# A change to a kernel

A Trainium2 kernel in Tile. Each change is traced through the code before it is run; then its result is given, and at the end why.

## The inputs

From the reference program:

~~~python
D_MODEL = 2048
BATCH = 1
SEQ = 256
DEPTH = 2
HEAD_DIM = 128
ROT_DIM = HEAD_DIM // 4
ROPE_THETA = 500000.0
NORM_EPS = 1e-6
D_FF = 4 * D_MODEL
D_PLE = 256
N_A_LAYERS = DEPTH // 2
N_B_LAYERS = DEPTH - N_A_LAYERS
QBLOCK = 128
NEG_INF = -1e30
FORCE_SCORE = 1e9
TINY = 1e-20
DILATED_GROUPS = ((128, 1), (512, 4), (2048, 16))
HEADS_PER_GROUP_A = D_MODEL // (2 * HEAD_DIM)
NSA_HEADS = D_MODEL // HEAD_DIM
NSA_KV_GROUPS = 4
CMP_LEN = 32
CMP_STRIDE = 16
CMP_HIDDEN = 2 * HEAD_DIM
SLC_LEN = 64
SLC_TOP_N = 16
WIN_LEN = 512
N_NSA_BRANCH = 3
kernel_name = "yoco_dilated_nsa_hybrid"
_drawn_inputs = setup_inputs
def setup_inputs(seed: int = 0) -> dict:
    key = jax.random.key(seed)
    ks = jax.random.split(key, 24)
    f32 = jnp.float32
    def nrm(k, shape, fan_in, scale=1.0):
        return jax.random.normal(k, shape, f32) * (scale * fan_in ** -0.5)
    def gain(k, shape):
        return 1.0 + 0.02 * jax.random.normal(k, shape, f32)
    GA = len(DILATED_GROUPS)
    a_in_cols = 3 * GA * HEADS_PER_GROUP_A * HEAD_DIM
    a_out_rows = HEADS_PER_GROUP_A * HEAD_DIM
    b_q_cols = NSA_HEADS * HEAD_DIM + N_NSA_BRANCH * NSA_HEADS
    kv_cols = 6 * NSA_KV_GROUPS * HEAD_DIM
    return {
        "x": jax.random.normal(ks[0], (BATCH, SEQ, D_MODEL), f32),
        "p": jax.random.normal(ks[1], (DEPTH, BATCH, SEQ, D_PLE), f32),
        "a_w_in": nrm(ks[2], (N_A_LAYERS, D_MODEL, a_in_cols), D_MODEL),
        "a_w_out": nrm(ks[3], (N_A_LAYERS, a_out_rows, D_MODEL), a_out_rows),
        "b_w_qg": nrm(ks[4], (N_B_LAYERS, D_MODEL, b_q_cols), D_MODEL),
        "b_w_out": nrm(ks[5], (N_B_LAYERS, NSA_HEADS * HEAD_DIM, D_MODEL), NSA_HEADS * HEAD_DIM),
        "kv_norm_g": gain(ks[6], (D_MODEL,)),
        "w_kv_shared": nrm(ks[7], (D_MODEL, kv_cols), D_MODEL),
        "cmp_pe_k": 0.1 * jax.random.normal(ks[8], (CMP_LEN, HEAD_DIM), f32),
        "cmp_w1_k": nrm(ks[9], (CMP_LEN * HEAD_DIM, CMP_HIDDEN), CMP_LEN * HEAD_DIM),
        "cmp_w2_k": nrm(ks[10], (CMP_HIDDEN, HEAD_DIM), CMP_HIDDEN, 2.0),
        "cmp_pe_v": 0.1 * jax.random.normal(ks[11], (CMP_LEN, HEAD_DIM), f32),
        "cmp_w1_v": nrm(ks[12], (CMP_LEN * HEAD_DIM, CMP_HIDDEN), CMP_LEN * HEAD_DIM),
        "cmp_w2_v": nrm(ks[13], (CMP_HIDDEN, HEAD_DIM), CMP_HIDDEN, 2.0),
        "attn_norm_g": gain(ks[14], (DEPTH, D_MODEL)),
        "mlp_norm_g": gain(ks[15], (DEPTH, D_MODEL)),
        "mlp_w1": nrm(ks[16], (DEPTH, D_MODEL, D_FF), D_MODEL),
        "mlp_w2": nrm(ks[17], (DEPTH, D_FF, D_MODEL), D_FF, 0.5),
        "ple_norm_g": gain(ks[18], (DEPTH, D_MODEL)),
        "ple_w_gate": nrm(ks[19], (DEPTH, D_MODEL, D_MODEL), D_MODEL),
        "ple_w_proj": nrm(ks[20], (DEPTH, D_PLE, D_MODEL), D_PLE, 0.5),
        "final_norm_g": gain(ks[21], (D_MODEL,)),
    }
def setup_inputs(seed=0):
    import zlib
    import numpy as np
    out = dict(_drawn_inputs(seed))
    spreads = {}
    factors = {'kv_norm_g': 6.148,
     'cmp_pe_k': 4.098,
     'attn_norm_g': 6.448,
     'mlp_norm_g': 3.634,
     'ple_norm_g': 64.0,
     'final_norm_g': 7.596,
     'cmp_pe_v': 8.0}
    for name, (base, spread) in spreads.items():
        noise = np.random.default_rng([zlib.crc32(name.encode()), seed]).standard_normal(out[name].shape)
        drawn = base * np.exp(spread * noise) if base else spread * noise
        out[name] = __import__('jax').numpy.asarray(drawn.astype(out[name].dtype))
    for name, factor in factors.items():
        out[name] = (out[name] * factor).astype(out[name].dtype)
    return out
~~~

## The kernel

This version passes the check below. Parts that the changes do not touch are left out, as marked.

~~~python
import math
from contextlib import ExitStack
import numpy as np
import concourse.bass as bass
import concourse.tile as tile
from concourse import mybir
from concourse._compat import with_exitstack
F32 = mybir.dt.float32
F32R = mybir.dt.float32r
AF = mybir.ActivationFunctionType
ALU = mybir.AluOpType
P = 128
D = 2048
T = 256
KT = D // P
DH = 128
EPS = 1e-6
SCALE = DH ** -0.5
NEG = -1e30
TINY = 1e-20
HA = 8
NGA = 3
HB = 16
GB = 4
# ... lines 25 to 31 stand in the diff
H_BUFS = 20
SPLIT_AHEAD = 3
RAW_BUFS, HI_BUFS, LO_BUFS = 4, 6, 5
G_ATTN, G_MLP, G_PLE, G_KV, G_FIN = 0, 2, 4, 6, 7
def f32(ap):
    return ap.bitcast(F32)
def residues(ap):
    return ap.rearrange("p (n r) -> p r n", r=4)
def lined(ap):
    return ap.rearrange("p (r n) -> p r n", r=4)
class Program:
    def __init__(self):
        self.steps, self.active, self.waiting, self.after = [], [], [], []
    def op(self, fn):
        self.steps.append((None, fn))
    def chunk(self, src, fn, kind="w"):
        self.steps.append(((src, kind), fn))
    def collect(self, fn):
        kept, self.steps = self.steps, []
        fn()
        got, self.steps = self.steps, kept
        return got
    def advance(self):
        started, self.waiting = self.waiting, []
        going = []
        for g in self.active + started:
            try:
                (self.after if next(g) == "tensor" else going).append(g)
            except StopIteration:
                pass
        self.active = going
    def finish_tensor(self):
        after, self.after = self.after, []
        for g in after:
            self.begin(g)
    def until(self, cond):
        for _ in range(100):
            if cond():
                return
            self.advance()
            self.finish_tensor()
        raise RuntimeError("a step waits for what no earlier step makes")
    def begin(self, g):
        try:
            next(g)
            self.active.append(g)
        except StopIteration:
            pass
    def run(self, load, copy, sub):
        units = [u for u, _ in self.steps if u is not None]
        raw, hi, lo = {}, {}, {}
        loaded = at = copied = subbed = 0
        held = {"w": 0, "A": 0}
        for unit, fn in self.steps:
            if unit is None:
                g = fn()
                if g is not None:
# ... lines 89 to 95 stand in the diff
            while loaded < len(units) and loaded <= far:
                src, kind = units[loaded][0], units[loaded][1].replace("F", "w")
                if kind in held:
                    if held[kind] >= {"w": RAW_BUFS, "A": R7_BUFS}[kind]:
                        break
                    held[kind] += 1
                raw[loaded] = load(loaded, src, kind)
                loaded += 1
            def subtract():
                nonlocal subbed
                kind = units[subbed][1]
                lo[subbed] = sub(subbed, raw.pop(subbed), hi[subbed], kind)
                if kind in "wBF":
                    held[{"B": "A", "F": "w"}.get(kind, kind)] -= 1
                subbed += 1
            while copied < loaded and copied <= at + ahead + (ahead > 0):
                kind = units[copied][1]
                if kind in "BC":
                    before = max(n for n in range(copied) if units[n][1] == "DB"["BC".index(kind)])
                    while subbed <= before:
                        subtract()
                hi[copied] = copy(copied, raw[copied], kind)
                copied += 1
            while subbed < copied and subbed <= at + ahead:
                subtract()
            if not starting:
                self.advance()
            self.waiting += fn(hi.pop(at), lo.pop(at)) or []
            self.finish_tensor()
            at += 1
        self.until(lambda: not self.active and not self.waiting)
@with_exitstack
def kernel_body(ctx: ExitStack, tc: tile.TileContext, a: dict, out: bass.AP):
    nc = tc.nc
    ctx.enter_context(tc.manual_schedule())
    prog = Program()
    const = ctx.enter_context(tc.tile_pool(name="const", bufs=1))
    xpool = ctx.enter_context(tc.tile_pool(name="x", bufs=1))
    stat = ctx.enter_context(tc.tile_pool(name="stat", bufs=2))
    tmp = ctx.enter_context(tc.tile_pool(name="tmp", bufs=2))
    xap = ctx.enter_context(tc.tile_pool(name="xa", bufs=KT))
    wpool = ctx.enter_context(tc.tile_pool(name="w", bufs=4))
    pspool = ctx.enter_context(tc.tile_pool(name="ps", bufs=1, space=bass.MemoryType.PSUM))
    cur = {}
    twos = [4]
    def mm(*args, **kw):
        twos[0] = 4
        nc.tensor.matmul(*args, **kw)
    def flip(*args):
        twos[0] = 4
        nc.tensor.transpose(*args)
    def three_twos():
        twos[0] = 3
    def one_two():
        twos[0] = 1
    def open_pool(key):
        es = ExitStack()
        cur[key] = es.enter_context(tc.tile_pool(name=key, reuse_waits="tile", bufs=1))
        cur[key + "/es"] = es
    def close_pool(key):
        cur.pop(key)
        cur.pop(key + "/es").close()
    def bank():
        return pspool.tile([P, 512], F32, tag="mm", name="mm", bufs=4)
    def banks2():
        return pspool.tile([P, 2, 512], F32, tag="at", name="at", bufs=2)
    gains = const.tile([P, 8, KT], F32, name="gains")
    xp = [xpool.tile([P, 2 * T], F32, name=f"x{j}") for j in range(KT // 2)]
    x = [xp[k // 2][:, k % 2 * T:(k % 2 + 1) * T] for k in range(KT)]
# ... lines 165 to 171 stand in the diff
    pair = const.tile([P, 64], F32, name="pair")
    warm = const.tile([P, 1], F32, name="warm")
    nc.scalar.copy(warm, ones[:, :1])
    def load_x(j):
        nc.sync.dma_start(xp[j], a["xT"][:, j * 2 * T:(j + 1) * 2 * T])
    seven = {}
    def load(n, src, kind):
        if kind == "A":
            t = cur["h"].tile([P, 2 * CH], F32, tag="r7", name="r7", bufs=R7_BUFS)
            for i in range(2):
                nc.sync.dma_start(t[:, i * CH:(i + 1) * CH], src[i])
            seven["load"] = t
            return t
        if kind != "w":
            return seven["load"]
        t = wpool.tile([P, CH], F32, tag="raw", name="raw", bufs=RAW_BUFS)
        for c in pieces(n):
            nc.sync.dma_start(t[:, c], src[:, c])
        if n < KT // 2 - 1:
            load_x(n + 1)
        return t
    def pieces(n):
        return [slice(0, CH // 2), slice(CH // 2, CH)] if n == 0 else [slice(0, CH)]
    def part_of(t, kind):
        if kind == "A":
            return t[:, 512:1536]
        if kind == "D":
            return t[:, 1536:]
        return seven["T"]
    def slabs():
        return [next(seven["slabs"]) for _ in range(2)]
    def copy(n, t, kind):
        if kind == "F":
            hi = slabs()
            for i in range(2):
                nc.scalar.copy(hi[i], t[:, i * 512:(i + 1) * 512])
            return hi
        hi = wpool.tile([P, CH], F32R, tag="hi", name="whi", bufs=HI_BUFS)
        if kind != "w":
            src = part_of(t, kind)
# ... lines 212 to 218 stand in the diff
        return hi
    def sub(n, t, hi, kind):
        if kind == "F":
            lo = slabs()
            for i in range(2):
                nc.vector.tensor_sub(lo[i], t[:, i * 512:(i + 1) * 512], f32(hi[i]))
            return lo
        lo = wpool.tile([P, CH], F32R, tag="lo", name="wlo", bufs=LO_BUFS)
        if kind != "w":
            src = part_of(t, kind)
            w = src.shape[1]
            nc.vector.tensor_sub(lo[:, :w], src, f32(hi)[:, :w])
            if kind == "D":
                s = seven["T"] = cur["h"].tile([P, CH], F32, tag="T", name="T", bufs=1)
                b11_22 = t.rearrange("p (a b c) -> p a b c", a=2, b=2)[:, :, 1, :]
                nc.vector.tensor_add(s.rearrange("p (a c) -> p a c", a=2), b11_22,
                                     t[:, None, :512].to_broadcast([P, 2, 512]))
            if kind == "B":
                s = seven["T"]
                nc.vector.tensor_add(s[:, :512], s[:, :512], t[:, 1536:])
# ... lines 239 to 244 stand in the diff
        def __init__(self):
            self.acc, self.n, self.done, self.r = None, 0, 0, None
        def square(self, k, eng=None):
            s = stat.tile([P, T], F32, tag="acc", name="acc") if self.n == 0 else \
                tmp.tile([P, T], F32, tag="sq", name="sq", bufs=3)
            if self.n == 0:
                self.acc = s
            if eng is None:
                nc.scalar.activation(s, x[k], AF.Square)
            else:
                eng.tensor_mul(s, x[k], x[k])
            self.n += 1
            return s
        def add(self, s, eng=None):
            if s is not self.acc:
                (eng or nc.vector).tensor_add(self.acc, self.acc, s)
            self.done += 1
        def column(self, parts):
            ps = banks2()[:, 0, :] if parity[0] else bank()
            for j in range(2):
                for i, p in enumerate(parts):
                    mm(ps[:, j:j + 1], p[:, j * P:(j + 1) * P], ones[:, :1],
                                     start=i == 0, stop=i == len(parts) - 1)
            three_twos()
            return ps
        def root(self, ps):
            self.v, self.z = (stat.tile([P, 2], F32, tag=n, name=n) for n in ("sv", "sz"))
            nc.vector.tensor_scalar(self.v, ps[:, :2], 1.0 / D, EPS, op0=ALU.mult, op1=ALU.add)
            nc.scalar.activation(self.z, self.v, AF.Sqrt)
        def invert(self):
            v, z = self.v, self.z
            y, r = (stat.tile([P, 2], F32, tag=n, name=n) for n in ("sy", "col"))
            nc.vector.reciprocal(y, z)
            nc.vector.tensor_mul(z, y, y)
# ... lines 279 to 287 left out
        def factor(self, roped=False):
            while self.done < KT:
                yield
            yield "tensor"
            ps = self.column([self.acc])
            yield
            self.root(ps)
            yield
            self.invert()
            yield "tensor"
            rp = self.spread(ps)
            yield
            r = stat.tile([P, T], F32, tag="sr", name="sr", bufs=1)
            nc.scalar.copy(r, rp)
            if roped:
                yield
                self.rc = stat.tile([P, T], F32, tag="rc", name="rc", bufs=1)
                self.rs = stat.tile([32, T], F32, tag="rs", name="rs", bufs=1)
                inner, table = (lined, residues) if roped == "residues" else (lined, lined)
                nc.vector.tensor_mul(inner(self.rs), inner(r[:32, :]), table(ropeS))
                nc.vector.tensor_copy(self.rc, r)
                nc.vector.tensor_mul(inner(self.rc[:32, :]), inner(r[:32, :]), table(ropeC))
            self.r = r
        @property
        def rb(self):
            return self.r
    def split_hi(k, gi):
        t = xap.tile([P, 2 * T], F32R, tag="xa", name="xa")
        nc.scalar.activation(t[:, :T], x[k], AF.Identity, scale=gains[:, gi, k:k + 1])
        return t
    def split_lo(t, k, gi):
        nc.vector.scalar_tensor_tensor(t[:, T:], x[k], gains[:, gi, k:k + 1], f32(t[:, :T]),
                                       op0=ALU.mult, op1=ALU.subtract)
    def split_residues(k, gi, to):
        t = xap.tile([P, 2 * T], F32R, tag="xa", name="xa")
# ... lines 323 to 328 stand in the diff
    def split_x(k, gi, to):
        t = split_hi(k, gi)
        yield
        split_lo(t, k, gi)
        to[k] = t
    def renorm(k, gi, to, norm):
        t = split_hi(k, gi)
        s = norm.square(k)
        yield
        split_lo(t, k, gi)
        to[k] = t
        norm.add(s)
    def have(acts, k):
        prog.until(lambda: acts[k] is not None)
        return acts[k]
    def mm_tiles(hi, lo, tiles):
        n = 0
        while n < len(tiles):
            by = 2 if n < 2 * twos[0] else 1
            for ps, col, rhs, first, _ in tiles[n:n + by]:
                nc.tensor.matmul(ps, hi[:, col:col + P], rhs, start=first, stop=False)
            for ps, col, rhs, _, last in tiles[n:n + by]:
                nc.tensor.matmul(ps[:, :T], lo[:, col:col + P], rhs[:, :T], start=False, stop=last)
            n += by
        twos[0] = 0
    def three(ps, hi, lo, col, rhs, first, last):
        mm(ps, hi[:, col:col + P], rhs[:, :T], start=first, stop=False)
        mm(ps, hi[:, col:col + P], rhs[:, T:], start=False, stop=False)
        mm(ps, lo[:, col:col + P], rhs[:, :T], start=False, stop=last)
    def sum_halves(ps):
        s = tmp.tile([P, T], F32, tag="es", name="es", bufs=4)
        nc.scalar.copy(s, ps[:, :T])
        t = tmp.tile([P, T], F32, tag="et", name="et", bufs=7)
        nc.vector.tensor_add(t, ps[:, T:], s)
        return t
    parity = [0]
    def four_banks():
# ... lines 366 to 368 left out
        return [p[:, i, :] for p in (banks2(), banks2()) for i in range(2)]
    def delayed(g, n):
        for _ in range(n):
            yield
        yield from g
    def quad(src, nk, acts, done, hooks=None, single_ring=False, late=False):
        st = []
        for c in range(nk // 2):
# ... lines 377 to 389 left out
            for fn in (hooks or {}).get(c, ()):
                prog.op(fn)
    def single(src, acts, done, mid=(), ring=bank, one_half=False):
        st = []
        for c in range(2):
            def step(hi, lo, c=c):
# ... lines 396 to 400 left out
                if one_half:
                    for ps, col, rhs, first, end in tiles:
                        three(ps[:, :T], hi, lo, col, rhs, first, end)
# ... lines 404 to 410 left out
    def token_major(src, acts, done, hooks=None, ring=bank):
        st = []
        for c in range(KT // 2):
            def step(hi, lo, c=c):
                if c == 0:
                    if ring is bank:
                        st.extend([bank(), bank()])
                    else:
                        b = banks2()
# ... lines 420 to 431 left out
            for fn in (hooks or {}).get(c, ()):
                prog.op(fn)
    def to_head(ps, norm, dst, roped, mark, late=0):
# ... lines 435 to 447 left out
            nc.vector.tensor_mul(sh, sh, norm.rs)
            nc.vector.tensor_add(dst[:32, :], dst[:32, :], sh)
        mark()
    def split_to(dst, src):
        nc.scalar.copy(dst[:, :T], src)
        yield
        nc.vector.tensor_sub(dst[:, T:], src, f32(dst[:, :T]))
    def add_to_x(k, ps):
        nc.vector.tensor_add(x[k], ps[:, :T], x[k])
        nc.vector.tensor_add(x[k], ps[:, T:], x[k])
    def new_x():
        return [None] * KT
    def out_proj(src, nk, oT, gi, to, norm, hooks, single_ring):
        for q in range(4):
            def done(f, ps, q=q):
                add_to_x(4 * q + f, ps)
                yield
                yield from renorm(4 * q + f, gi, to, norm)
            quad(lambda c, q=q: src[q * (nk // 2) + c], nk, oT, done, hooks if q == 0 else None,
                 single_ring and q == 0, "twos" if nk == HA else True)
            if q == 0 and single_ring:
                prog.op(lambda: parity.__setitem__(0, 1))
        if nk == HA:
            prog.op(one_two)
    def mlp(layer, xg, norm, to, norm2, pg):
        h = [None] * (4 * KT)
        kept, forms, acc = {}, {}, []
        def halves(ps):
            s = cur["h"].tile([P, 2 * T], F32, tag="ew", name="ew", bufs=3)
            nc.scalar.copy(s, ps)
            return s
        opened = [0]
        def mono():
            opened[0] += 1
# ... lines 482 to 488 stand in the diff
                t = tmp.tile([P, T], F32, tag="et", name="et", bufs=7)
                nc.vector.tensor_add(t, s[:, :T], s[:, T:])
            else:
                t = sum_halves(ps)
            yield
            while norm.r is None:
                yield
            nc.vector.scalar_tensor_tensor(t, t, 0.0, norm.rb, op0=ALU.max, op1=ALU.mult)
            yield
            nc.scalar.activation(t, t, AF.Square)
            ht = cur["h"].tile([P, 2 * T], F32R, tag="h", name="h", bufs=H_BUFS)
            yield from split_to(ht, t)
            h[k] = ht
            kept[k] = t
            if k % 2 == 0:
                return
            yield
            one, two = kept.pop(k - 1), kept.pop(k)
            a11, a21, a12, a22 = one[:, :P], one[:, P:], two[:, :P], two[:, P:]
            s = cur["h"].tile([P, 2 * T], F32, tag="ew", name="ew", bufs=3)
            d1, s2, s3, s4 = (s[:, i * P:(i + 1) * P] for i in range(4))
            nc.vector.tensor_sub(d1, a21, a22)
            nc.vector.tensor_sub(s3, a11, a21)
            nc.vector.tensor_sub(s2, d1, a11)
            nc.vector.tensor_add(s4, a12, s2)
            yield
            sh = cur["h"].tile([P, 2 * T], F32R, tag="fh", name="fh", bufs=5)
            nc.scalar.copy(sh, s)
            yield
            sl = cur["h"].tile([P, 2 * T], F32R, tag="fl", name="fl", bufs=5)
            nc.vector.tensor_sub(sl, s, f32(sh))
            forms[k // 2] = sh, sl
        def seven_products(j, which):
            def put(i, act, hi, lo, col):
                ah, al = act
                wh, wl = hi[:, col:col + 512], lo[:, col:col + 512]
                ps = acc[(2, 3, 4, 5, 6, 1, 7)[i]]
# ... lines 526 to 534 left out
            def step(hi, lo):
                if which == "A":
                    if j == 0:
                        acc.extend(bank() for _ in range(4))
# ... lines 539 to 542 left out
                elif which == "B":
# ... lines 544 to 553 left out
        def finish():
            p3, p5, p7, p6, p1, p2, p4 = acc[1:]
# ... lines 556 to 572 left out
            for n in range(2):
                flat.append(banks2().rearrange("p a b -> p (a b)"))
# ... lines 575 to 580 left out
            for n in range(2):
                for i in range(2):
                    y = xp[4 + 2 * n + i]
# ... lines 584 to 593 left out
        def down_done(b, k, ps):
            s = halves(ps)
            nc.vector.tensor_add(x[k], s[:, :T], x[k])
            nc.vector.tensor_add(x[k], s[:, T:], x[k])
            if b == NFB - 1:
                yield
                yield from renorm(k, G_PLE + layer, to, norm2)
        def up(k):
            base = layer * 128 + 8 + 2 * (k - 4)
            single(lambda c: a["w1"][base + c], xg, lambda ps: up_done(k, ps), ring=mono)
        def down(b, f):
            base = layer * 64 + 2 * (b * 8 + f)
            single(lambda c: a["w2d"][base + c], Shifted(h, b * KT), lambda ps: down_done(b, f, ps),
                   ring=mono)
        quad(lambda c: a["w1"][layer * 128 + c], KT, xg, lambda f, ps: up_done(f, ps, False),
             {4: [norm.factor]}, late=True)
        order = [("u", k) for k in range(4, KT)]
        for b in range(NFB):
            nxt = [("u", k) for k in range((b + 1) * KT, (b + 2) * KT)] if b < NFB - 1 else []
            d = [("d", b, f) for f in range(8)]
            order += d[:4] + nxt[:4] + d[4:] + nxt[4:]
        parts = [(j, n) for j in range(32) for n in (("AD", "B", "C") if j else ("A", "DB", "C"))]
        made = {("u", k): -3 for k in range(4)}
        made.update((what, n) for n, what in enumerate(order))
        first, last = 2, len(order) - 2
        ready = [3 * sum(made["u", 2 * j + 1] <= n - 3 for j in range(32)) for n in range(last + 1)]
        done = 0
        for n, what in enumerate(order):
            if n == len(order) - 7:
                prog.op(lambda: load_p(layer, pg))
            if what[0] == "u":
                up(what[1])
            else:
                down(*what[1:])
# ... lines 628 to 634 stand in the diff
                for p in which:
                    seven_products(j, p)
                done += 1
        assert done == len(parts)
        prog.op(lambda: parity.__setitem__(0, 0))
    def last_features(layer, pg, xg, norm, norm2, gates):
        xt, kept, st, e = [], [], {}, {}
        feature = slice(D - 512, D)
        one = lambda n: stat.tile([P, 2], F32, tag=n, name=n)
        def products(ps, acts, k, j, wh, wl, first, last):
            t = have(acts, k)
            th, tl = t[:, j * P:(j + 1) * P], t[:, T + j * P:T + (j + 1) * P]
            for lhs, w in ((th, wh), (tl, wh), (th, wl)):
                mm(ps, lhs, w, start=first and lhs is th and w is wh, stop=last and w is wl)
        def projection(hi, lo):
            ps = [bank(), bank()]
            for k in range(2):
                cols = slice(k * 512, (k + 1) * 512)
                for j in range(2):
                    products(ps[j], pg, k, j, hi[:, cols], lo[:, cols], k == 0, k == 1)
            e["p"] = cur["h"].tile([P, CH], F32, tag="T", name="T", bufs=1)
            for j in range(2):
                nc.scalar.copy(e["p"][:, j * 512:(j + 1) * 512], ps[j])
            for j in range(2):
                flat = bank()
                for f in range(4):
                    flip(flat[:, f * P:(f + 1) * P], x[12 + f][:, j * P:(j + 1) * P], ident)
                xt.append(cur["h"].tile([P, 2 * T], F32, tag="ew", name="ew", bufs=3))
                nc.vector.tensor_copy(xt[j], flat)
            e["g"] = cur["h"].tile([P, 2 * T], F32, tag="ew", name="ew", bufs=3)
            nc.gpsimd.dma_start(e["g"], a["gF"])
        def pieces():
            for n in range(12):
                yield cur["h"].tile([P, 2 * T], F32R, tag="h", name="h", bufs=H_BUFS)
            for n in range(5):
                yield cur["h"].tile([P, 2 * T], F32R, tag="fh", name="fh", bufs=5)
                yield cur["h"].tile([P, 2 * T], F32R, tag="fl", name="fl", bufs=5)
            r7 = cur["h"].tile([P, 2 * CH], F32R, tag="r7", name="r7", bufs=R7_BUFS)
            for n in range(4):
                yield r7[:, n * 512:(n + 1) * 512]
        seven["slabs"] = pieces()
# ... lines 676 to 700 left out
        def early():
# ... lines 702 to 707 left out
            for j in range(2):
                mm(ps[:, j:j + 1], norm2.acc[:, j * P:(j + 1) * P], ones[:, :1], start=True, stop=True)
# ... lines 710 to 727 left out
            for n in range(6):
                if n % 2 == 0:
                    yield
                y = xp[n].rearrange("p (k t) -> p k t", k=2)[:, :, :P]
# ... lines 732 to 734 left out
        def rest():
# ... lines 736 to 742 left out
            flat = banks2()
            flat = [flat[:, 0, :], flat[:, 1, :], banks2()[:, 0, :]]
# ... lines 745 to 766 left out
        def second_half(c):
            half(1, c)
            prog.advance()
# ... lines 770 to 781 left out
    def load_p(layer, to):
# ... lines 783 to 786 left out
        for k in range(2):
            t = cur["h"].tile([P, 2 * T], F32R, tag="h", name="h", bufs=H_BUFS)
            yield from split_to(t, s[:, k * T:(k + 1) * T])
            to[k] = t
    def ple(layer, pg, xg, norm, nxt, norm2, last):
        pj = [None] * KT
        pair_of = {}
        def gate_done(k, ps):
# ... lines 795 to 806 left out
            if last or k < 12:
                s = norm2.square(k)
                if last:
# ... lines 810 to 812 left out
            else:
                yield from renorm(k, G_KV, nxt, norm2)
# ... lines 815 to 823 left out
        for q in range(4):
            if q == 2 and last:
# ... lines 826 to 842 left out
            if q == 3 and not last:
# ... lines 844 to 848 left out
            if q == 2 and last:
# ... lines 850 to 854 left out
    def start0():
        ps = bank()
        for _ in range(WARM_UP):
# ... lines 858 to 871 left out
    def square_pair(j):
# ... lines 873 to 877 left out
        nc.scalar.activation(s, xp[j], AF.Square)
# ... lines 879 to 881 left out
        if j == KT // 2 - 1:
            n_a0.acc = stat.tile([P, T], F32, tag="acc", name="acc")
            nc.vector.tensor_add(lined(n_a0.acc), residues(total[:, :T]), residues(total[:, T:]))
# ... lines 885 to 887 left out
    def qk_done(h, i, ps):
# ... lines 889 to 893 left out
        yield from to_head(ps, n_a0, qk[h][:, i * T:(i + 1) * T], True, mark)
# ... lines 895 to 898 left out
        nc.scalar.activation(v, ps, AF.Identity, scale=n_a0.col[:, j:j + 1])
# ... lines 900 to 910 left out
    def a_scores(h):
        prog.until(lambda: ready.get(h) == 6)
        sb = banks2()
# ... lines 914 to 935 left out
    def a_transpose(h):
        prog.until(lambda: h in sm)
        p = sm.pop(h)
        sb = banks2()
# ... lines 940 to 952 left out
    def a_pv(h, wide=False):
# ... lines 954 to 957 left out
        pv = (banks2()[:, 0, :] if wide else bank())[:, :T]
# ... lines 959 to 977 left out
    v_unit(0, hooks, banks2)
# ... lines 979 to 1006 left out
    def start1():
# ... lines 1008 to 1011 left out
        for h in range(0, HB, 2):
# ... lines 1013 to 1015 left out
        open_pool("B")
        pb = cur["B"]
# ... lines 1018 to 1049 left out
    def o_tile():
        return cur["O"].tile([P, 4 * T], F32R, tag="oB", name="oB", bufs=HB // 2)
# ... lines 1052 to 1055 left out
    def raw_quad(n, i, hooks=None):
        def done(f, ps):
            def mark():
                ready[n] = ready.get(n, 0) + 1
            yield from to_head(ps, n_b1, lambda: zt[n][:, f * T:(f + 1) * T], False, mark, f)
        quad(lambda c: a["w_kv"][i * 8 + c], KT, x_kv, done, hooks)
    def key_quad(n, i, which, hooks=None):
        def done(f, ps):
            t = tmp.tile([P, T], F32, tag="et", name="et", bufs=7)
            yield from to_head(ps, n_b1, t, True, lambda: None, 2 * f)
# ... lines 1066 to 1070 left out
            ready[n] = ready.get(n, 0) + 1
        quad(lambda c: a["w_kv"][i * 8 + c], KT, x_kv, done, hooks)
    def value_unit(n, i, hooks=None):
# ... lines 1074 to 1085 left out
        token_major(lambda c: a["w_kv"][i * 8 + c], x_kv, done, hooks, banks2)
    def z_group(n, b):
        prog.until(lambda: ready.get("r" + n) == GB)
# ... lines 1089 to 1110 left out
                if c == 0:
                    st.append(ring()[:, :256])
                for i in range(4):
                    zl = z[:, 4 * (c % 2) + i].rearrange("p a g n -> p (a g n)")
                    cols = slice(i * 256, (i + 1) * 256)
                    mm(st[0], zl, hi[:, cols], start=c == 0 and i == 0, stop=False)
                    mm(st[0], zl, lo[:, cols], start=False, stop=c == 7 and i == 3)
                return [gelu(n, st[0])] if c == 7 else []
            prog.chunk(a["w_c1"][(0 if n == "k" else 8) + c], step)
            if c % 2 == 1:
                m, b = (n, c // 2 + 2) if c < 5 else (then, c // 2 - 2)
                if m:
                    prog.op(lambda m=m, b=b: z_group(m, b))
    def gelu(n, ps):
        s = tmp.tile([P, T], F32, tag="et", name="et", bufs=7)
        nc.scalar.copy(s, ps)
        yield
        yield "tensor"
        y = bank()[:64, :256]
        mm(y, pair, s, start=True, stop=True)
        yield
        t = tmp.tile([64, T], F32, tag="et", name="et", bufs=7)
        u = tmp.tile([64, T], F32, tag="et", name="et", bufs=7)
        nc.scalar.activation(t, y, AF.Square)
        yield
        nc.vector.tensor_scalar(t, t, 0.044715, 1.0, op0=ALU.mult, op1=ALU.add)
        nc.vector.tensor_mul(t, y, t)
        yield
        nc.scalar.activation(t, t, AF.Tanh, scale=math.sqrt(2.0 / math.pi))
        yield
        nc.vector.scalar_tensor_tensor(u, t, 1.0, y, op0=ALU.add, op1=ALU.mult)
        yield
        yield "tensor"
        ps = bank()
# ... lines 1145 to 1155 stand in the diff
            mm(ps[:64, :DH], uT[:, k * 64:(k + 1) * 64], zt["w2_k"][:, k, :],
                             start=k == 0, stop=k == 1)
        yield
        kc = cur["B"].tile([64, DH], F32, name="kc")
        nc.scalar.mul(kc, ps[:64, :DH], 0.5)
        yield
        w = cur["B"].tile([64, 32], F32, name="kcr")
        nc.vector.tensor_mul(w[:, :16], kc[:, 16:32], zt["rcS"][:, :16])
        nc.vector.tensor_mul(w[:, 16:], kc[:, :16], zt["rcS"][:, 16:])
        nc.vector.tensor_mul(kc[:, :32], kc[:, :32], zt["rcC"])
        nc.vector.tensor_add(kc[:, :32], kc[:, :32], w)
        yield
        yield "tensor"
        ps = bank()
        flip(ps[:, :64], kc, ident[:64, :64])
        yield
        for g in range(GB):
            nc.scalar.copy(kt(g, 0)[:, :16], ps[:, 16 * g:16 * g + 16])
        yield
        for g in range(GB):
            nc.vector.tensor_sub(kt(g, 1)[:, :16], ps[:, 16 * g:16 * g + 16], f32(kt(g, 0)[:, :16]))
        ready["kc"] = True
    def comp_v(uT):
        u3, v = kvt["u3"], kvt["vc"]
        dst = u3[:, :, :, :48].rearrange("p g k (n c) -> p g k n c", n=3)
        for k in range(2):
            one = uT[:, k * 64:(k + 1) * 64].rearrange("p (g c) -> p g c", g=GB)
            nc.scalar.mul(dst[:, :, k], one[:, :, None, :].to_broadcast([P, GB, 3, 16]), 0.5)
        yield
        yield "tensor"
        ps = bank()[:64, :]
        for g in range(GB):
            for k in range(2):
                mm(ps[:, g * DH:(g + 1) * DH], u3[:, g, k, :], zt["w2_v"][:, k, :],
                   start=k == 0, stop=k == 1)
        yield
        nc.scalar.copy(v[:64, :], ps)
        yield
        nc.vector.tensor_sub(v[32:48, :], ps[32:48, :], f32(v[32:48, :]))
        ready["vc"] = True
# ... lines 1196 to 1271 left out
    def b_scores(h, ring=bank):
# ... lines 1273 to 1275 left out
        first = ring()
        if ring is not bank:
            first = first[:, 0, :]
        sc = banks2().rearrange("p a b -> p (a b)")
        n0 = 16 + T
        lo0 = 512 - n0
        for qp, kp, go, end in ((0, 0, True, False), (1, 0, False, False), (0, 1, False, True)):
            q0, q1 = (q[:, qp * T + j * P:qp * T + (j + 1) * P] for j in range(2))
            mm(first[:, :n0], q0, kt(g, kp)[:, :n0], start=go, stop=end)
# ... lines 1285 to 1287 left out
        ps = cur["S"]
# ... lines 1289 to 1295 left out
        parts = ((0, ce[:, :16], first[:, :16], kvt["mc"][:, 0, 0, :]),
                 (1, ce[:, 16:], sc[:, lo0:lo0 + 16], kvt["mc"][:, 0, 1, :]),
                 (2, p[:, :P], first[:, 16:16 + P], kvt["m0"]),
                 (4, p[:, P:T], first[:, 16 + P:n0], kvt["m0"]),
                 (3, two(p[:, T:2 * T]), late[:, :, 0, :], two(kvt["m1"])),
                 (5, two(p[:, 2 * T:]), late[:, :, 1, :], two(kvt["m1"])))
        for i, dst, src, mask in parts:
# ... lines 1303 to 1306 left out
        for i, dst, src, mask in parts:
# ... lines 1308 to 1318 left out
        nc.vector.tensor_mul(sums, sums, kvt["gs"].rearrange("p j (b h) -> p h b j", h=HB)[:, h, :3, :])
# ... lines 1320 to 1328 left out
    def b_transpose(h):
        prog.until(lambda: ("b", h) in sm)
        p = sm.pop(("b", h))
        pc = kvt["pc", h % 2]
        tr = banks2().rearrange("p a b -> p (a b)")
        for i, src in enumerate((p[:, :P], p[:, T:T + P], p[:, P:T], p[:, 2 * T:2 * T + P],
                                 f32(pc), p[:, T + P:2 * T], p[:, 2 * T + P:])):
            flip(tr[:, i * P:(i + 1) * P], src, ident)
        yield
        pt = pt_tile()
        pl = cur["S"].tile([P, T], F32, tag="pl", name="pl", bufs=1)
        nc.scalar.copy(pt[:, :6 * P], tr[:, :6 * P])
        nc.scalar.copy(pt[:64, 5 * P:6 * P], tr[64:, 4 * P:5 * P])
        nc.scalar.copy(pl, tr[:, 5 * P:7 * P])
        yield
        nc.vector.tensor_sub(pt[:, 6 * P:10 * P], tr[:, :4 * P], f32(pt[:, :4 * P]))
        sm["bT", h] = pt, pl
    oB = [None] * HB
    def b_pv(h, wide=False):
        prog.until(lambda: ("bT", h) in sm and "vc" in ready)
        g = h // 4
        pt, pl = sm.pop(("bT", h))
        pv = (banks2()[:, 0, :] if wide else bank())[:, :T]
        c = slice(g * DH, (g + 1) * DH)
        for b, v in enumerate((kvt["vs", 0], kvt["vw", 0])):
            high, low = (pt[:, n * P + b * T:n * P + (b + 1) * T] for n in (0, 6))
            for vp, pp in ((0, high), (0, low), (1, high)):
                mm(pv, v[:, vp, c], pp, start=b == vp == 0 and pp is high, stop=False)
            mm(pv[:, P:], kvt[("vs", "vw")[b], 1][:, c], pl[:, b * P:(b + 1) * P],
               start=False, stop=False)
        mm(pv, kvt["vc"][:, c], pt[:, 4 * P:6 * P], start=False, stop=True)
        yield
        o = pairs[h - h % 2][:, h % 2 * 2 * T:(h % 2 + 1) * 2 * T]
        yield from split_to(o, pv)
        oB[h] = o
    for h in range(HB):
        mid = [lambda h=h: b_pv(h - 4)] if h >= 4 else []
        if h >= 3:
            mid.append(lambda h=h: b_transpose(h - 3))
        single(lambda c, h=h: a["w_q"][2 * h + c], x_a1, lambda ps, h=h: q_done(h, ps), mid)
# ... lines 1369 to 1378 stand in the diff
    prog.op(lambda: open_pool("h"))
    mlp(1, x_m1, n_m1, x_p1, n_p1, p1)
    ple(1, p1, x_p1, n_p1, None, n_fin, True)
    prog.run(load, copy, sub)
    close_pool("h")
def _quads(w):
    k, n = w.shape
    return w.reshape(k // 256, 2, P, n // 512, 512).transpose(3, 0, 2, 1, 4).reshape(-1, P, CH)
def _singles(w):
    n = w.shape[1] // P
    return w.reshape(2, 8, P, n, P).transpose(3, 0, 2, 1, 4).reshape(-1, P, CH)
def _sevens(w):
    w = w.reshape(-1, 2, P, 2, 512)
    one = np.concatenate([w[:, 0, :, 1], w[:, 0, :, 0]], 2)
    two = np.concatenate([w[:, 1, :, 0], w[:, 1, :, 1]], 2)
    return np.stack([one, two], 1).reshape(-1, P, CH)
def _feature_major(v):
    k = v.shape[1]
    return v.T.reshape(k // P, P, -1).transpose(1, 0, 2).reshape(P, -1)
def _tables():
    f = np.float32
    inv = f(500000.0) ** (-np.arange(16, dtype=f) * f(2.0 / 32))
    t = np.arange(T)
    def cs(pos):
        ang = pos.astype(f)[:, None] * inv[None, :]
        c, s = np.cos(ang).astype(f), np.sin(ang).astype(f)
        return np.concatenate([c, c], 1), np.concatenate([-s, s], 1)
    c, s = cs(t)
    tab = {"ropeC": c.T, "ropeS": s.T, "ident": np.eye(P, dtype=f)}
    cmp_pos = np.minimum(np.arange(16), 14) * 16 + 31
    c, s = cs(np.tile(cmp_pos, GB))
    tab["rcC"], tab["rcS"] = c, s
    d = t[:, None] - t[None, :]
    valid = [(d >= 0) & (d <= 128), (d >= 0) & (d % 4 == 0), (d >= 0) & (d % 16 == 0)]
# ... lines 1413 to 1424 left out
def _layout(i):
    a = dict(_tables())
    a["xT"] = _feature_major(i["x"][0])
# ... lines 1428 to 1445 left out
    a["w_q"] = _singles(qg[:, :HB * DH])
    gate = np.concatenate([qg[:, HB * DH:], np.zeros((D, 64 - 3 * HB), np.float32)], 1)
# ... lines 1448 to 1455 left out
def kernel(**inputs):
    import concourse.bacc as _bacc
    import concourse.tile as _tile
    from concourse import mybir as _mybir
    from concourse.bass_utils import run_bass_kernel_spmd as _run
# ... lines 1461 to 1473 left out
~~~

## The check

Each version is built for the chip and then run in the instruction-level simulator with its race detector on. The run must end, and the outputs must be finite and agree with the reference within bounds. A version can fail by a data race, a semaphore race, a deadlock, NaN or inf, wrong values, a read of memory that it has not written, or a refusal by the build. The simulator fills memory that was never written with NaN and refuses most reads of bytes that still belong to an earlier tile. Tile gives a tile its slot at its first write; tiles of one tag take their slots in the order in which the code first writes them, while other ready work may be reordered; a deadlock over slots is found when the kernel is built.

## Change 1, to the kernel above

~~~diff
--- before.py
+++ after.py
@@ -25,7 +25,7 @@
 NFB = 4
 CH = 1024
 ROPE_SWAP = [(j + 16) % 32 for j in range(32)]
-WARM_UP = 11
+WARM_UP = 8
 DMA_AHEAD = 7
 DMA_AHEAD_LATER = 10
 R7_BUFS = 2
@@ -89,7 +89,7 @@
                     self.begin(g)
                 continue
             starting = at < KT // 2
-            if starting:
+            if starting and at:
                 self.advance()
             ahead = max(0, min(SPLIT_AHEAD, at - KT // 2 + 2))
             far = at + (DMA_AHEAD if at < 100 else DMA_AHEAD_LATER)
@@ -165,7 +165,8 @@
     ones = const.tile([P, P], F32, name="ones")
     nc.vector.memset(ones, 1.0)
     nc.scalar.dma_start(gains, a["gains"])
-    nc.scalar.dma_start(xp[0], a["xT"][:, :2 * T])
+    nc.sync.dma_start(xp[0][:, :T], a["xT"][:, :T])
+    nc.scalar.dma_start(xp[0][:, T:], a["xT"][:, T:2 * T])
     ident = const.tile([P, P], F32, name="ident")
     ropeC = const.tile([32, T], F32, name="ropeC")
     ropeS = const.tile([32, T], F32, name="ropeS")
@@ -212,7 +213,7 @@
             nc.scalar.copy(hi[:, :src.shape[1]], src)
             return hi
         for c in pieces(n):
-            if n == 0:
+            if n == c.start == 0:
                 nc.vector.tensor_copy(hi[:, c], t[:, c])
             else:
                 nc.scalar.copy(hi[:, c], t[:, c])
@@ -239,6 +240,8 @@
                 nc.vector.tensor_add(s[:, 512:], s[:, :512], t[:, CH:1536])
             return lo
         for c in pieces(n):
+            if n == 0:
+                prog.advance()
             nc.vector.tensor_sub(lo[:, c], t[:, c], f32(hi)[:, c])
         return lo
     class Norm:
@@ -323,6 +326,8 @@
         gain = gains[:, gi, k:k + 1]
         nc.scalar.activation(lined(t[:, :T]), residues(x[k]), AF.Identity, scale=gain)
         yield
+        if k == 1:
+            yield
         nc.vector.scalar_tensor_tensor(lined(t[:, T:]), residues(x[k]), gain, lined(f32(t[:, :T])),
                                        op0=ALU.mult, op1=ALU.subtract)
         to[k] = t
@@ -482,7 +487,7 @@
             if not acc:
                 at = [banks2(), banks2()]
                 acc.extend([at[0][:, 0, :], at[0][:, 1, :], at[1][:, 0, :], at[1][:, 1, :]])
-            return acc[2 if opened[0] == 2 else 0]
+            return acc[{2: 2, 4: 4}.get(opened[0], 0)]
         def up_done(k, ps, alone=True):
             if alone:
                 s = halves(ps)
@@ -628,7 +633,7 @@
             if not first <= n <= last:
                 continue
             spare = min(ready[m] - (m - n) for m in range(n, last + 1) if ready[m] < len(parts) or m == n)
-            even = len(parts) * (n - first + 1) // (last - first + 1)
+            even = math.ceil(len(parts) * (n - first + 1) / (last - first + 1))
             upto = max(done + 1, min(even, spare)) if n < last else len(parts)
             while done < min(upto, len(parts)):
                 j, which = parts[done]
@@ -1145,11 +1150,14 @@
         for k in range(2):
             flip(ps[:, k * 64:(k + 1) * 64], u[:, k * P:(k + 1) * P], ident[:64, :64])
         yield
-        uT = cur["B"].tile([P, P], F32, name="uT", tag="uT", bufs=2)
+        if n == "v":
+            yield from comp_v(ps)
+            return
+        uT = cur["B"].tile([P, P], F32, name="uT", tag="uT", bufs=1)
         nc.scalar.copy(uT, ps[:, :P])
         yield
         yield "tensor"
-        yield from (comp_k(uT) if n == "k" else comp_v(uT))
+        yield from comp_k(uT)
     def comp_k(uT):
         ps = bank()
         for k in range(2):
@@ -1369,10 +1377,10 @@
         if h:
             prog.op(lambda h=h: b_scores(h - 1))
     hooks = {0: [lambda: b_pv(HB - 4, True), lambda: b_transpose(HB - 3)],
-             1: [lambda: b_scores(HB - 1, banks2)],
              2: [lambda: b_pv(HB - 3, True), lambda: b_transpose(HB - 2)],
-             4: [lambda: b_pv(HB - 2, True), lambda: b_transpose(HB - 1)],
-             5: [lambda: b_pv(HB - 1, True)]}
+             3: [lambda: b_scores(HB - 1, banks2)],
+             5: [lambda: b_pv(HB - 2, True), lambda: b_transpose(HB - 1)],
+             6: [lambda: b_pv(HB - 1, True)]}
     out_proj(a["w_oB"], HB, oB, G_MLP + 1, x_m1, n_m1, hooks, True)
     for key in ("S", "B", "O"):
         prog.op(lambda key=key: close_pool(key))
~~~

### Trace

1. Hunks in order.
- `WARM_UP` 11 → 8: trips of the warm-up loop in `start0`.
- `run`: no `advance()` at chunk 0.
- `xp[0]`: two half DMAs, SP and ACT.
- `copy`: second half of chunk 0's hi goes to ACT.
- `sub`: `prog.advance()` before each half of chunk 0.
- `split_residues`: one more yield for k = 1.
- `mono`: fourth opening returns `acc[4]` (a "mm" bank), not `acc[0]`.
- `even`: floor → ceil, so seven-product chunks move earlier.
- `gelu`: the "v" path gives PSUM to `comp_v`; tag `uT` drops to one slot.
- Hooks of the last `out_proj`: `b_scores(15)` 1 → 3, pv14/transpose15 4 → 5, pv15 5 → 6.

2. Start, x load. `xp[0]` is [P, 512]. The DMAs write `[:, :T]` and `[:, T:]`, together all 512 columns, before `start0` reads them, if it does. Both sources are the same slices of `xT` as before, so the bytes are covered; Tile supplies the completion waits.

3. Start, chunk 0. `pieces(0)` is (0:512), (512:1024). `n == c.start == 0` holds only for the first, so DVE writes hi[0:512] and ACT hi[512:1024]; for n = 1, `1 == 0` is false and ACT copies, as before. Both are SBUF to F32R writes, a form ACT already does for n ≥ 1. Each half of `lo` reads the same half of `hi`.

4. Is `advance()` inside `sub` re-entrant? `sub` is called from `subtract()` in `run`, not from a generator, so `self.active` is not being walked. At at = 0, `ahead = max(0, min(3, -6)) = 0`; chunk 0 is copied, then subtracted, with two advances. A generator yielding "tensor" at the first sits in `self.after` until `finish_tensor`, so the second does not resume it twice. For k = 1: hi at begin, the second yield at advance 1, lo and `to[k] = t` at advance 2. Any shortfall is met by `have`, which runs `until`.

5. Could the extra advance read an x pair whose DMA is not yet traced? Loading precedes it: four raw slots give loads 0..3 at chunk 0, thus `load_x(1..4)`; chunk 1 adds pair 5. Net, a generator is one advance further on than before. The code that staggers the generators is left out; the printed lines put pairs up to c+4 in place at chunk c, and nothing printed needs more.

6. `mono`. Its list has four entries until `acc.extend(bank() for _ in range(4))` in step "A" of j = 0. Is `acc[4]` there at opening 4? `order` starts u4, u5, u6, u7: openings 1..4 at n = 0..3. At n = 2, `upto ≥ done + 1 = 1`, so chunk (0, "A") is queued before u7. Index 4 exists.

7. Is `acc[4]` free then? `order` has 12 + 3·24 + 8 = 92 entries, last = 90, and the divisor is 89. New `even` at n = 2: ceil(96/89) = 2. `spare`: ready[3] − 1 = 5, ready[27] − 25 = 30 − 25 = 5, ready[51] − 49 = 54 − 49 = 5, so 5. Hence "A" and "DB" of j = 0 both run before u7. Under floor, "DB" came after u7. Question: does D or B accumulate in `acc[4]`? If so, u7's start matmul would destroy it.

8. The put calls are left out, but `finish` names `p3, p5, p7, p6, p1, p2, p4 = acc[1:]`, so `acc[4]` is p6. The weights are `[b12, b11, b21, b22]` by `_sevens`. "A" takes columns 512:1536, b11 and b21: the plain products with a11 and a12. "D" takes b22, which pairs with s4. "B" takes T, two sums with b12, which pair with d1 and s3. `if kind == "B"` then adds b22 into T, and "C" uses that sum, which pairs with s2. In Winograd's naming those are p1, p2; p3; p5, p7; and p6, p4. So `acc[4]` belongs to "C", and D and B use `acc[1]`, `acc[2]`, `acc[3]`. This is inferred from the names, since lines 526–553 are left out; no printed line contradicts it.

9. When does "C" of j = 0 run? At n = 3, ceil(192/89) = 3, so right after u7. Ahead of its `fn`, its chunk calls `self.advance()`, which starts `up_done(7)`; its first act is `s = halves(ps)`, an ACT copy of `acc[4]`. Only then does `fn` trace C's matmul into that bank. The read is traced before the overwrite, and Tile orders PE behind it. u7's group in that bank has ended before C's first matmul.

10. Later trips. Middle: n = 46, ceil(96·45/89) = 49 against floor 48, capped by `spare`. If done ≤ spare(n−1) ≤ spare(n) − 1, then `done + 1` stays within the allowance. Last: n = 89 gives 95, n = 90 takes the 96th, and the assert holds. The sequence A, D, B, C per j is unchanged, so `T`, with one slot, sees the same order, and products running sooner release `fh`, `fl` and `h` slots sooner. `held["A"]` falls at each B subtraction as before. No new cycle arises.

11. `gelu` for "v". `comp_v(ps)` does two `nc.scalar.mul` reads of `ps[:, k*64:(k+1)*64]`, written by the two flips, 128 partitions by 64 columns each. ACT may read PSUM; the Trainium skill's PSUM page says so for any dtype at an element-aligned address. The output is in SBUF. The stride-0 dim has the same form as on `uT`. The bank is read at the step where the copy used to be. `comp_v` yields "tensor" before its own matmuls. Only k now uses `uT`, so one slot is enough. `kvt["u3"]` is made in a part left out; `comp_v` reaches it sooner, with the whole of `gelu` still in front.

12. Hooks. Quad chunk c needs `oB[2c]`, `oB[2c+1]`; hook c is queued after chunk c. pv12 at 0 and pv13 at 2 precede chunk 6; pv14 at 5 and pv15 at 6 precede chunk 7, where `have` drives `until` through `split_to`. `b_transpose(14)` at 2 needs scores 14, queued after single 15. `b_transpose(15)` at 5 needs scores 15 from 3.

13. "at" ring of two slots: a transpose followed one chunk later by `b_scores(15)` was hooks 0 → 1 and is now 2 → 3, the same distance with the same readers pending on ACT and DVE, none of which depends on the new scores. From scores to the next pv the gap is now two chunks rather than one. `pc` slot 1: transpose13 read it at hook 0, scores15 rewrites it at 3. `pl` has one slot: pv(h) is begun before transpose(h+1) at hooks 2 and 5. The order closes.

14. Weighing. The riskiest access is u7 into `acc[4]` after "DB" of j = 0. It is closed by p6 being a "C" product and by `halves` being traced at the advance ahead of C; the first half rests on inference. The early advances rest partly on unseen code. No fault was established, so a pass is expected.

Verdict before the run: it passes the check (chance of passing: 84 in 100).

### Result

The version passed the check.

## Why change 1 passed

A near version read memory that it had not written, or went out of bounds:

~~~text
RuntimeError: Attempt to read data for sbuf tensor x0_79 (id: 7) accessed memory that's uninitialized
~~~

From that version to this one:

~~~diff
--- before.py
+++ after.py
@@ -167,4 +167,5 @@
     nc.scalar.dma_start(gains, a["gains"])
     nc.sync.dma_start(xp[0][:, :T], a["xT"][:, :T])
+    nc.scalar.dma_start(xp[0][:, T:], a["xT"][:, T:2 * T])
     ident = const.tile([P, P], F32, name="ident")
     ropeC = const.tile([32, T], F32, name="ropeC")
@@ -186,8 +187,6 @@
             return seven["load"]
         t = wpool.tile([P, CH], F32, tag="raw", name="raw", bufs=RAW_BUFS)
-        for i, c in enumerate(pieces(n)):
+        for c in pieces(n):
             nc.sync.dma_start(t[:, c], src[:, c])
-            if n == i == 0:
-                nc.sync.dma_start(xp[0][:, T:], a["xT"][:, T:2 * T])
         if n < KT // 2 - 1:
             load_x(n + 1)
~~~

The place that could most easily have broken is the load of the first x pair. `x[1]` is `xp[0][:, T:]`. This version traces `nc.scalar.dma_start(xp[0][:, T:], a["xT"][:, T:2 * T])` during setup, beside the SP DMA of `xp[0][:, :T]`. Both stand before `prog.run`, so all 512 columns have a writer ahead of every step, and Tile orders the readers behind it.

The near version had no such line. It issued the same DMA inside `load`, under `if n == i == 0:`, after the first piece of weight chunk 0. `run` begins the ops that stand before the first chunk (`self.begin(g)`, then `continue`) without calling `load`; only a chunk step reaches `while loaded < len(units) and loaded <= far:`. A read of the second half by an op ahead of chunk 0 was therefore traced before its writer, and Tile had no write to wait for. The message names `x0_79`, which fits `name=f"x{j}"` with j = 0. The reader is likely `split_residues` on `x[1]`; the message does not name it and the op that begins it is left out.

The rule, from the code and the message: a dependency follows the order in which the code traces accesses, so the write must be traced before the read.

The trace in hindsight. The forecast was right. Step 2 decided it: both half DMAs cover the 512 columns "before `start0` reads them", which is what the near version lacked; what `start0` reads is left out, but the order holds whatever it reads, since both DMAs are traced in setup. Recounted, the 92 entries, divisor 89, `spare` of 5 at n = 2, 49 against 48 at n = 46, and pairs 1 to 4 loaded at chunk 0 all hold. Step 14 ranked `acc[4]` as riskiest, while the near version broke at `xp[0]`. Step 8 inferred the product banks from names, step 5 rested on unseen code, and step 11 on an unseen `kvt["u3"]`. The pass settles these doubts for the simulator only; a run on a chip: not run.

To carry over. When a change moves a load into a callback of a step runner, check that the callback is traced before the first op that reads those bytes, counting ops begun ahead of the first chunk.
